# A change to a kernel

A Trainium2 kernel in raw Bass for eight cores. Each change is traced through the code before it is run; then its result is given, and at the end why.

## The inputs

From the reference program:

~~~python
D_MODEL = 1024
BATCH = 8
SEQ = 2048
DEPTH = 1
DEC_BATCH = 128
DEC_SEQ = 4
PAST_LEN = 16384
PAGE_SIZE = 128
N_META = 16
MIX_WIDTH = D_MODEL
POOL_WIDTH = MIX_WIDTH // 2
POOL_WINDOWS = (2, 4, 8, 16)
POOL_GROUPS = len(POOL_WINDOWS)
POOL_GC = POOL_WIDTH // POOL_GROUPS
POOL_CTX = max(POOL_WINDOWS) - 1
MLSTM_WIDTH = MIX_WIDTH - POOL_WIDTH
N_HEADS = 4
HEAD_DIM = MLSTM_WIDTH // N_HEADS
CHUNK = 64
D_FF = 4 * D_MODEL
EPS = 1e-6
IN_COLS = POOL_WIDTH + 4 * MLSTM_WIDTH + 2 * N_HEADS
kernel_name = "hymba_pool_mlstm_decoder_step"
def setup_inputs(seed: int = 0) -> dict:
    key = jax.random.key(seed)
    ks = jax.random.split(key, 20)
    f32 = jnp.float32
    nrm = lambda k, s, sc: jax.random.normal(k, s, f32) * sc
    b_forget = jnp.linspace(3.0, 6.0, N_HEADS)[None, :] + nrm(ks[9], (DEPTH, N_HEADS), 0.1)
    b_input = nrm(ks[10], (DEPTH, N_HEADS), 0.1)
    return {
        'x_prompt': nrm(ks[0], (BATCH, SEQ, D_MODEL), 1.0),
        'x_sample': nrm(ks[1], (DEC_BATCH, DEC_SEQ, D_MODEL), 1.0),
        'state_pool': nrm(ks[2], (DEPTH, DEC_BATCH, POOL_CTX, POOL_WIDTH), 1.0),
        'state_C': nrm(ks[3], (DEPTH, DEC_BATCH, N_HEADS, HEAD_DIM, HEAD_DIM), 0.3),
        'state_n': nrm(ks[4], (DEPTH, DEC_BATCH, N_HEADS, HEAD_DIM), 0.3),
        'state_m': nrm(ks[5], (DEPTH, DEC_BATCH, N_HEADS), 0.5),
        'meta_tokens': nrm(ks[6], (N_META, D_MODEL), 1.0),
        'norm1': 1.0 + nrm(ks[7], (DEPTH, D_MODEL), 0.05),
        'w_in': nrm(ks[8], (DEPTH, D_MODEL, IN_COLS), D_MODEL ** -0.5),
        'b_gate': jnp.concatenate([b_input, b_forget], axis=-1),
        'w_pool': nrm(ks[11], (DEPTH, POOL_GROUPS, POOL_GC, POOL_GC), POOL_GC ** -0.5),
        'pool_scale': 1.0 + nrm(ks[12], (DEPTH, POOL_WIDTH), 0.1),
        'head_gain': 1.0 + nrm(ks[13], (DEPTH, N_HEADS, HEAD_DIM), 0.05),
        'w_out': nrm(ks[14], (DEPTH, MIX_WIDTH, D_MODEL), MIX_WIDTH ** -0.5),
        'norm2': 1.0 + nrm(ks[15], (DEPTH, D_MODEL), 0.05),
        'w_up': nrm(ks[16], (DEPTH, D_MODEL, D_FF), D_MODEL ** -0.5),
        'w_down': nrm(ks[17], (DEPTH, D_FF, D_MODEL), D_FF ** -0.5),
        'norm_f': 1.0 + nrm(ks[18], (D_MODEL,), 0.05),
    }
~~~

## The kernel

This version passes the check below. Parts that the changes do not touch are left out, as marked.

~~~python
import numpy as np
import concourse.bass as bass
import concourse.mybir as mybir
from contextlib import ExitStack
from concourse.bass_utils import run_bass_kernel_spmd
F32 = mybir.dt.float32
BF16 = mybir.dt.bfloat16
ALU = mybir.AluOpType
AF = mybir.ActivationFunctionType
NCORES = 8
D = 1024
SEQ = 2048
NT = 16
# ... lines 14 to 17 left out
QSC = float(128 ** -0.5)
# ... lines 19 to 25 stand in the diff
S_SLOT = 13
for _t in range(NT):
    _n = _t + 2
# ... lines 29 to 35 stand in the diff
        M_SEQ += [('nv', SAMP), ('nt', SAMP)]
# ... lines 37 to 40 left out
NM = {k: n for n, k in enumerate(M_SEQ)}
N0 = {k: n for n, k in enumerate(T0_SEQ)}
N1 = {k: n for n, k in enumerate(T1_SEQ)}
# ... lines 44 to 50 left out
SD = {w: n + 1 for n, w in enumerate(['wsm0', 'wsm1', 'wsm2', 'wsm3', 'kwm', 'kws', 'qss', 'n1a', 'pr0', 'pr1', 'pr2', 'pr3',
                                      'dn', 'zs0', 'zs1', 'zs2', 'zs3', 'd1', 'd2', 'd3', 'r2', 's1', 's3',
# ... lines 53 to 59 stand in the diff
FILL = {}
for _t in range(NT):
# ... lines 62 to 71 left out
for _t in range(NT):
# ... lines 73 to 76 left out
UP_SAMP = 112
UP_P7 = 116
U_ALL = 132
def pair_block(m):
    return (m // 16, m % 16) if m < UP_SAMP else (7, m - UP_P7)
# ... lines 82 to 96 stand in the diff
    nc = bass.Bass("TRN2", target_bir_lowering=False, dynamic_dma_scratch_size=4096)
    te, se, ve, ge, sy = nc.tensor, nc.scalar, nc.vector, nc.gpsimd, nc.sync
    def din(name, shape):
        return nc.dram_tensor(name, list(shape), F32, kind="ExternalInput").ap()
    def dout(name, shape):
        return nc.dram_tensor(name, list(shape), F32, kind="ExternalOutput").ap()
    xp = din("xp", [SEQ, D]); xs = din("xs", [64, D]); meta = din("meta", [16, D])
    spool = din("spool", [128, 4 * 16 * 19])
# ... lines 105 to 109 left out
    yp = dout("yp", [SEQ, D]); ys = dout("ys", [64, D])
    pool_p = dout("pool_p", [128, 4, 15]); C_p = dout("C_p", [128, 4, 129]); m_p = dout("m_p", [4, 1])
    pool_s = dout("pool_s", [128, 4 * 16 * 19]); C_s = dout("C_s", [128, 64, 128])
    n_s = dout("n_s", [128, 64]); m_s = dout("m_s", [4, 16])
    x2d = nc.dram_tensor("x2d", [17 * 128, D], F32, kind="Internal").ap()
# ... lines 115 to 121 stand in the diff
        off = {}
        def sb(name, shape, dt=F32, at=None):
            n = 1
            for s in shape[1:]:
                n *= s
            size = n * (4 if dt == F32 else 2)
            o = base[0] if at is None else at
            t = nc.alloc_sbuf_tensor_at(name, list(shape), dt, offset=o, align_bytes=2 if dt == BF16 else 4)
            if at is None:
                base[0] = o + ((size + 31) // 32) * 32
            assert o + size <= top, (name, o + size)
            off[name] = o
            return t
# ... lines 135 to 138 left out
        def S(name):
            if name not in sems:
                sems[name] = es.enter_context(nc.semaphore("s_" + name))
            return sems[name]
# ... lines 143 to 149 left out
        hgB = sb("hgB", [128, 512]); gcols = sb("gcols", [128, 21])
# ... lines 151 to 154 left out
        xt = [sb("xt%d" % i, [128, D]) for i in range(4)]
        stat = sb("stat", [128, 12]); st1, st2, stf = stat[:, 0:2], stat[:, 2:4], [stat[:, 4 + 4 * i:8 + 4 * i] for i in range(2)]
        xn2T = [sb("xn2T%d" % i, [128, 8, 256], BF16) for i in range(2)]
        rr = [sb("rr%d" % i, [128, 512]) for i in range(2)]
        ast = [sb("ast%d" % i, [128, 2, 4, 128], BF16) for i in range(2)]
        vtS = sb("vtS", [80, 4, 130], BF16); ktm = sb("ktm", [80, 4, 128], BF16); wsm = sb("wsm", [80, 17, 4])
        decS = sb("decS", [128, 4, 16]); qss = sb("qss", [128, 4, 64], BF16); PtS = sb("PtS", [64, 4, 64], BF16)
        numC = sb("numC", [128, 4, 64]); Zs = sb("Zs", [128, 4, 64], BF16); ogs = sb("ogs", [64, 512])
        colS = sb("colS", [80, 12]); colSw = sb("colSw", [64, 20]); C0b = sb("C0b", [128, 8, 128], BF16)
# ... lines 164 to 167 left out
        kT = [sb("kT%d" % i, [128, 4, 128], BF16) for i in range(2)]
        vt = [sb("vt%d" % i, [128, 4, 130], BF16) for i in range(2)]
        og = [sb("og%d" % i, [128, 512]) for i in range(2)]
        utile = [sb("utile%d" % i, [128, 4, 143]) for i in range(2)]
        Wa = sb("Wa", [128, 4, 143]); Wb = sb("Wb", [128, 3, 143])
        zt = [sb("zt%d" % i, [128, 4, 128], BF16) for i in range(2)]
        Dt = sb("Dt", [128, 4, 128]); RB = sb("RB", [128, 4, 128])
        gx = [sb("gx%d" % i, [36, 2, 128]) for i in range(2)]; rowsP = sb("rowsP", [4, 5, 128])
# ... lines 176 to 178 left out
        FM = [sb("FM%d" % i, [4, 2, 128]) for i in range(2)]
        colL = [sb("colL%d" % i, [128, 12]) for i in range(3)]; colW = [sb("colW%d" % i, [128, 16]) for i in range(2)]
        dec = [sb("dec%d" % i, [128, 4]) for i in range(2)]
# ... lines 182 to 186 left out
        Us = sb("Us", [128, 64, 19], at=e6); Usa = sb("Usa", [128, 64, 19], at=e6 + 4864); Usb = sb("Usb", [128, 48, 19], at=e6 + 9728)
# ... lines 188 to 191 left out
        Dts = sb("Dts", [64, 4, 64], at=e5); RBs = sb("RBs", [128, 4, 64], at=e5 + 1024); kwm = sb("kwm", [80, 4, 128], BF16, at=e5 + 2048)
        xnTs = sb("xnTs", [128, 8, 80], BF16, at=e5 + 3072); qTs = sb("qTs", [128, 4, 64], BF16, at=e5 + 4352)
        kTs = sb("kTs", [128, 4, 80], BF16, at=e5 + 4864)
        rowsS = sb("rowsS", [4, 5, 128], at=off["xn2T1"]); den8 = sb("den8", [64, 8], at=e5 + 7104)
        pb = ((mix_base + 63) // 64) * 64
# ... lines 197 to 202 stand in the diff
        kz = [sb("kz%d" % i, [64, 4, 128], BF16, at=off['wup2'] + 2048 + 1024 * i) for i in range(2)]
        AA_, EMN_, WS_, MR_, LF_ = range(5)
# ... lines 205 to 207 left out
        def m_bank(w, t):
            return PM[NM[(w, t)] % 2]
        def h4(ap):
# ... lines 211 to 220 stand in the diff
            return 80 if t == SAMP else 128
        def pe_program():
            def free_a(w, t):
                n = NA[(w, t)]
                if n >= 2:
                    te.wait_ge(S('a%d_drained' % (n % 2)), n // 2)
            def filled_a(ins, w, t):
                ins.then_inc(S('a%d_filled' % (NA[(w, t)] % 2)), 1)
            def free_m(w, t):
                n = NM[(w, t)]
                if n >= 2:
                    te.wait_ge(S('m%d_drained' % (n % 2)), n // 2)
            def filled_m(ins, w, t):
                ins.then_inc(S('m%d_filled' % (NM[(w, t)] % 2)), 1)
# ... lines 235 to 248 left out
            def fm(w, t):
                n, X, b = width(t), x_of(t), a_bank(w, t)
                if w == 'q' and t == SAMP:
                    n = 64
                free_a(w, t)
                te.wait_ge(S('w_in_' + w), 16)
                for c in range(4):
                    for k in range(8):
                        ins = te.matmul(b[:, c * 128:c * 128 + n], lhsT=INPROJ[w][:, k, c * 128:(c + 1) * 128], rhs=X[:, k, 0:n],
                                        start=k == 0, stop=k == 7)
                filled_a(ins, w, t)
# ... lines 260 to 289 left out
            def fill(t, place):
                for m in range(M_FIRST[(t, place)], M_FIRST[(t, place)] + FILL[t][place]):
                    up(m)
# ... lines 293 to 319 left out
            def state(t):
# ... lines 321 to 325 left out
                else:
                    te.wait_ge(S('t1_drained'), N1[('kT', t)] + 1)
                K_, V_ = (kwm, vtS) if t == SAMP else (kw, vt[t % 2])
                for w, h0 in (('c01', 0), ('c23', 2)):
                    free_m(w, t)
# ... lines 331 to 336 stand in the diff
                free_a('pool', t)
# ... lines 338 to 388 left out
            te.wait_ge(S('a%d_drained' % (NA[('k', SAMP)] % 2)), NA[('k', SAMP)] // 2 + 1)
            for h in range(4):
                ins = te.transpose(out=T1[0:80, h * 128:(h + 1) * 128], in_=kTs[:, h, :], identity=ident_bf[:])
            ins.then_inc(S('t1_filled'), 1)
# ... lines 393 to 402 stand in the diff
# ... lines 403 to 427 left out
            for t in range(NT):
# ... lines 429 to 434 left out
# ... lines 435 to 440 stand in the diff
                if n < NT:
# ... lines 442 to 450 stand in the diff
# ... lines 451 to 488 left out
            for n in range(17):
                t = DOWN[n]
                rows_ = 64 if t == SAMP else 128
                av = a_view(n)
                for half in range(2):
                    d = 2 * n + half
# ... lines 495 to 504 stand in the diff
                if 2 <= n < 10:
                    sample_state(n - 2)
        def a_view(n):
            if DOWN[n] == SAMP:
                return aTl[n % 3][:].rearrange("p f c -> p (f c)")[:, 0:2048].rearrange("p (f c) -> p f c", c=64)
            return aTl[n % 3][:]
        def act_program():
            def A(out, in_, func, **kw):
                return se.activation(out=out, in_=in_, func=func, **kw)
            def own(ins):
                own.n += 1
                return ins.then_inc(S('act'), 1)
            own.n = 0
            def after_own(ins):
                ins._wait_ge(S('act'), own.n)
                return ins
# ... lines 521 to 525 left out
            def m_filled(w, t):
                n = NM[(w, t)]
                se.wait_ge(S('m%d_filled' % (n % 2)), n // 2 + 1)
            def m_drained(ins, w, t):
                ins.then_inc(S('m%d_drained' % (NM[(w, t)] % 2)), 1)
# ... lines 531 to 545 left out
            def softplus(t):
                n = width(t)
                g_ = gx_of(t)
                se.wait_ge(S('gate'), NG[('TT', t)])
                own(A(g_[32:36, 1, 0:n], g_[32:36, 1, 0:n], AF.Exp, scale=-1.0))
                after_own(A(g_[32:36, 1, 0:n], g_[32:36, 1, 0:n], AF.Ln, bias=1.0)).then_inc(S('softplus'), 1)
# ... lines 552 to 558 stand in the diff
                se.wait_ge(S('u_filled'), m + 1)
                if m >= 2:
                    se.wait_ge(S('sq_done'), m - 1)
                A(rr[m % 2][:], PU[m % 2][:], AF.Relu).then_inc(S('rr_full'), 1)
            def fill(t, place):
                for m in range(M_FIRST[(t, place)], M_FIRST[(t, place)] + FILL[t][place]):
                    relu(m)
# ... lines 566 to 591 left out
            def o_gate(t):
                n = 64 if t == SAMP else 128
                o_ = ogs if t == SAMP else og[t % 2]
                c = NA[('o', t)]
                se.wait_ge(S('a%d_drained' % (c % 2)), c // 2 + 1)
                own(A(o_[0:n, :], o_[0:n, :], AF.Ln, bias=1.0))
# ... lines 598 to 616 stand in the diff
                if t == S_SLOT + 1:
                    se.wait_ge(S('samp'), SD['mh3'])
                for w, h0 in (('n01', 0), ('n23', 2)):
                    m_filled(w, t)
                    m_drained(A(numS[:, h0:h0 + 2, :], m_bank(w, t)[:, 0:258].rearrange("p (h t) -> p h t", h=2), AF.Copy), w, t)
# ... lines 622 to 660 left out
            A(decr[:, :], rowsS[:, MR_, 0:64].rearrange("h (j t) -> h j t", t=4)[:, :, 3], AF.Exp, scale=-1.0).then_inc(S('decr'), 1)
            gate_exps(SAMP)
            v_evict(1)
# ... lines 664 to 680 stand in the diff
            se.wait_ge(S('spool_in'), 16)
# ... lines 682 to 685 left out
# ... lines 686 to 692 stand in the diff
# ... lines 693 to 696 left out
            for t in range(NT):
# ... lines 698 to 705 left out
                if n < NT:
                    u_evict(n)
                    gate_exps(n)
                head_rstd(t, 128, colW[t % 2])
                fill(t, 'u')
                if n < NT:
# ... lines 712 to 720 stand in the diff
# ... lines 721 to 739 left out
# ... lines 740 to 746 stand in the diff
# ... lines 747 to 750 left out
                after_own(A(s_[0:rows_, 1:2], s_[0:rows_, 1:2], AF.Exp, scale=-0.5)).then_inc(S('frstd'), 1)
        def dve_program():
# ... lines 753 to 786 left out
            def m_filled(w, t):
                n = NM[(w, t)]
                ve.wait_ge(S('m%d_filled' % (n % 2)), n // 2 + 1)
            def m_drained(ins, w, t):
                ins.then_inc(S('m%d_drained' % (NM[(w, t)] % 2)), 1)
            def m_drained_wait(w, t):
                n = NM[(w, t)]
                ve.wait_ge(S('m%d_drained' % (n % 2)), n // 2 + 1)
# ... lines 795 to 823 left out
            def gate_samp():
# ... lines 825 to 850 left out
                gate(after_gate(tt(rows[:, WS_, 0:n], rows[:, AA_, 0:n], rows[:, LF_, 0:n], ALU.subtract)), 'WSA', SAMP)
# ... lines 852 to 868 stand in the diff
                gate(after_gate(ts(rows[:, AA_, :], rows[:, AA_, :], Mc, ALU.subtract)), 'AAr', t)
# ... lines 870 to 882 left out
            def pt(t):
                m_filled('qk', t)
                ve.wait_ge(S('dt_ready'), t + 1)
                if t >= 1:
                    m_filled('n23', t - 1)
# ... lines 888 to 904 stand in the diff
                    o_ = a[:, 0, :, :].rearrange("p f c -> p (f c)")
                    rr_ = rr[m % 2][:]
                tt(o_, rr_, rr_, ALU.mult).then_inc(S('sq_done'), 1)
            def fill(t, place):
                for m in range(M_FIRST[(t, place)], M_FIRST[(t, place)] + FILL[t][place]):
                    square(m)
# ... lines 911 to 979 left out
# ... lines 980 to 986 stand in the diff
            ve.wait_ge(S('t1_filled'), N1[('kT', SAMP)] + 1)
# ... lines 988 to 993 stand in the diff
                m_drained(ve.tensor_copy(out=Cf[:, h0:h0 + 2, :], in_=m_bank(w, SAMP)[:, 0:258].rearrange("p (h t) -> p h t", h=2)), w, SAMP)
            m_filled('qk', SAMP)
            ve.wait_ge(S('dts_ready'), 2)
            m_drained(tt(PtS[:], h4(m_bank('qk', SAMP)[:])[0:64, :, 0:64], Dts[:], ALU.mult), 'qk', SAMP)
            c = NA[('q', SAMP)]
# ... lines 999 to 1005 stand in the diff
# ... lines 1006 to 1009 left out
            m_drained(after_samp(tt(n1s[:], n1s[:], m_bank('n1', SAMP)[:, 0:64].rearrange("p (h j) -> p h j", h=4), ALU.add)), 'n1', SAMP)
            m_filled('den', SAMP)
            m_drained(ve.tensor_copy(out=den8[:], in_=m_bank('den', SAMP)[0:64, 0:8]), 'den', SAMP)
# ... lines 1013 to 1021 left out
            for t in range(NT):
# ... lines 1023 to 1032 left out
                if n < NT:
# ... lines 1034 to 1039 stand in the diff
                mix_heads(t)
# ... lines 1041 to 1084 left out
            def sample_state(e):
                C_ = C0f[e % 3]
                ve.wait_ge(S('c0f%d' % (e % 3)), 16 * (e // 3 + 1))
                for jj in range(2):
                    j = 2 * e + jj
                    ve.wait_ge(S('cs_filled'), j + 1)
                    for h in range(4):
                        ins = stt(C_[:, jj * 4 + h, :], C_[:, jj * 4 + h, :], decS[:, h, j:j + 1], PS[j % 2][:, h * 128:(h + 1) * 128],
# ... lines 1093 to 1102 stand in the diff
                    ve.wait_ge(S('d_filled'), d + 1)
                    tt(xh, xh, PS[2 + d % 4][0:rows_, :], ALU.add).then_inc(S('d_drained'), 1)
# ... lines 1105 to 1110 left out
        def pool_program():
# ... lines 1112 to 1127 left out
            def window_sums(t):
# ... lines 1129 to 1140 left out
                tt(Wb[:, 2, 15:143], Wa[:, 3, 15:143], Wa[:, 3, 7:135], ALU.add)._wait_ge(S('sums'), 3 * t + 3).then_inc(S('win_sums'), 1)
            def context(t):
                n = NA[('u', t - 1)]
                ge.wait_ge(S('a%d_drained' % (n % 2)), n // 2 + 1)
                if t >= 2:
# ... lines 1146 to 1152 stand in the diff
                n = NA[('q', t)]
                ge.wait_ge(S('a%d_drained' % (n % 2)), n // 2 + 1)
# ... lines 1155 to 1184 left out
            pset(ge.memset(vt[0][:, :, 128:130], 1.0), 'vt0')
# ... lines 1186 to 1192 stand in the diff
            weights(w_out_sb[:, 4:8, :].rearrange("p k c -> p (k c)"), w_out_d[1], 'w_out1')
# ... lines 1194 to 1208 left out
            for t in range(NT):
# ... lines 1210 to 1224 left out
                if t == 1:
                    ge.wait_ge(S('samp'), SD['zs3'])
                    n = NA[('o', SAMP)]
                    ge.wait_ge(S('a%d_filled' % (n % 2)), n // 2 + 1)
# ... lines 1229 to 1236 stand in the diff
                if t == 0:
# ... lines 1238 to 1255 left out
            for j in range(16):
                if j >= 2:
                    ge.wait_ge(S('cs_filled'), j - 1)
                tt(kz[j % 2][:], ktm[0:64, :, :], wsm[0:64, j, :].unsqueeze(2).to_broadcast([64, 4, 128]), ALU.mult).then_inc(S('kz_ready'), 1)
        def sp_program():
            def dma(out, in_, sem):
                sy.dma_start(out=out, in_=in_, allow_slow_non_contiguous=True).then_inc(S(sem), 16)
            def x_load(i):
# ... lines 1264 to 1275 stand in the diff
                sy.wait_ge(S('a%d_drained' % (c % 2)), c // 2 + 1)
                dma(x2d[r0:r0 + n, :], xt[i % 4][0:n, :], 'x2o%d' % (i % 4))
            def x2_free(i):
                sy.wait_ge(S('x2o%d' % (i % 4)), 16 * (i // 4 + 1))
                sy.wait_ge(S('xn_ready'), N0[('x2', SAMP if i == 16 else i)] + 1)
# ... lines 1281 to 1361 stand in the diff
            n = NG[('MPR', NT - 1)]
            sy.wait_ge(S('gate'), n)
            dma(m_p, mpr, 'm_p')
# ... lines 1365 to 1371 stand in the diff
                    sy.wait_ge(S('d_filled'), 2 * (n - 2))
                if t == SAMP:
                    sy.wait_ge(S('ast0_out'), 16 * 30)
# ... lines 1375 to 1398 stand in the diff
                dma(C0f[e][:], sC[:, 8 * e:8 * e + 8, :], 'c0f%d' % e)
            for n in range(17):
                if n + 3 < 17:
# ... lines 1402 to 1417 stand in the diff
                    dma(C_s[:, 8 * e:8 * e + 8, :], C0f[e % 3][:], 'cs_out%d' % (e % 3))
# ... lines 1419 to 1421 left out
            sy.wait_ge(S('m_p'), 16)
# ... lines 1423 to 1495 left out
~~~

## The check

Each version is built for the chip and then run in the instruction-level simulator with its race detector on. The run must end, and the outputs must be finite and agree with the reference within bounds. A version can fail by a data race, a semaphore race, a deadlock, NaN or inf, wrong values, a read of memory that it has not written, or a refusal by the build. The simulator fills memory that was never written with NaN and refuses most reads of bytes that still belong to an earlier tile. The race detector takes semaphore waits and drains, with what follows from them, as order. Queue order serves between TensorE's matmuls and transposes, except in the row-tile case below; on another engine it does not order a compute instruction's write after an earlier compute instruction's read, whatever the distance. It also counts as data races, when nothing orders them, two engines on one PSUM bank and 32-partition quadrant, reads included; two matmuls from different row tiles of one tiling mode into one bank and quadrant; and two Pool instructions in which different Q7 cores both read or both write the same 16 partitions, the cores being counted from each operand's start partition. A wait on an engine's compute instruction covers its earlier compute instructions. Most reads of SBUF or PSUM bytes last written under another tensor's name are refused, padding included.

## Change 1, to the kernel above

~~~diff
--- before.py
+++ after.py
@@ -19,7 +19,9 @@
 SAMP = 'S'
 A_SEQ = [('g', SAMP), ('k', SAMP), ('g', 0), ('k', 0), ('g', 1), ('k', 1), ('v', SAMP), ('v', 0), ('v', 1),
          ('q', SAMP), ('q', 0), ('q', 1), ('u', SAMP), ('u', 0), ('u', 1), ('o', SAMP), ('o', 0), ('o', 1)]
-M_SEQ = [('c01', SAMP), ('c23', SAMP), ('qk', SAMP), ('n1', SAMP), ('den', SAMP)]
+M_SEQ = [('cl', SAMP), ('rb', SAMP), ('ds', SAMP), ('cl', 0), ('rb', 0), ('c01', SAMP), ('c23', SAMP), ('qk', SAMP), ('n1', SAMP),
+         ('den', SAMP)]
+EARLY = 4
 T0_SEQ = [('xn', SAMP), ('xn', 0), ('xn', 1), ('xn', 2)]
 T1_SEQ = [('kT', SAMP)]
 C0_SLOTS = range(3, 11)
@@ -29,7 +31,8 @@
     A_SEQ += [(_w, _n) for _w in 'guqkv' if _n < NT]
     A_SEQ += [('c0', _t - 3)] if _t in C0_SLOTS else []
     A_SEQ += [('pool', _t)] + ([('o', _n)] if _n < NT else []) + [('out0', _t), ('out1', _t)]
-    M_SEQ += [(_w, _t) for _w in ('qk', 'n01', 'n23', 'c01', 'c23')]
+    M_SEQ += [(_w, _t) for _w in ('qk', 'n01', 'n23')] + ([('cl', _t + 1), ('rb', _t + 1)] if _t + 1 < EARLY else [])
+    M_SEQ += [(_w, _t) for _w in ('c01', 'c23')]
     T0_SEQ += ([('xn', _t + 3)] if _t + 3 < NT else []) + [('x2', _t)]
     T1_SEQ += [('kT', _t), ('mh', _t)]
     if _t == S_SLOT:
@@ -53,7 +56,7 @@
                                       'mh0', 'mh1', 'mh2', 'mh3'])}
 PSET = {w: n + 1 for n, w in enumerate(['id0', 'ident_bf', 'wg0', 'wga', 'wgb', 'idf0', 'ident_f', 'zeros4', 'mc0', 'mc1', 'mc2',
                                         'maskb', 'ones_bf', 'ones_f', 'vtS', 'vt0', 'vt'])}
-DOWN = list(range(8)) + [SAMP] + list(range(8, 16))
+DOWN = [14, 15] + list(range(8)) + [SAMP] + list(range(8, 14))
 def ev(t):
     return 1 if t == SAMP else t + 2
 PLACES = ('g', 'u', 'k', 'mh', 'out', 'tr', 'x2')
@@ -82,15 +85,14 @@
 def stored_with(m):
     if m < UP_SAMP:
         return m // 2, m % 2
-    if m < UP_P7:
-        return 56 + m - UP_SAMP, 0
-    return 60 + (m - UP_P7) // 2, (m - UP_P7) % 2
+    return 56 + m - UP_SAMP, 0
 def groups_for(i):
     if i < 56:
         return 2 * i + 2
-    if i < 60:
-        return UP_SAMP + i - 55
-    return UP_P7 + 2 * (i - 60) + 2
+    return UP_SAMP + i - 55
+def x_loads(n):
+    b = (n + 2) % 4
+    return (6 if b == 0 else 5) + (n - (2, 3, 4, 5)[b]) // 4
 def ssq_of(t):
     return 15 if t == SAMP else t + 1 + (t > S_SLOT)
 def build_nc():
@@ -115,7 +117,6 @@
     aTd = nc.dram_tensor("aTd", [16, 128, 32, 128], BF16, kind="Internal").ap()
     aTs = nc.dram_tensor("aTs", [128, 32, 64], BF16, kind="Internal").ap()
     rowsd = nc.dram_tensor("rowsd", [17, 4, 4, 128], F32, kind="Internal").ap()
-    decd = nc.dram_tensor("decd", [4, 16], F32, kind="Internal").ap()
     with ExitStack() as es:
         base = [((nc.sbuf_base + 63) // 64) * 64]
         top = 229344
@@ -197,6 +198,7 @@
         wdn = [sb("wdn%d" % u, [128, 4, D], BF16, at=(off['wk'], off['wv'], off['wq'], off['wu'], off['wo'], pb, off['w_out_sb'],
                                                         off['w_out_sb'] + 8192)[u]) for u in range(8)]
         aTl = [sb("aTl%d" % i, [128, 32, 128], BF16, at=pb + 8192 * (i + 1)) for i in range(3)]
+        aT7 = sb("aT7", [128, 2, 32, 128], BF16, at=pb + 8192)
         assert pb + 4 * 8192 <= mix_free
         C0f = [sb("C0f%d" % i, [128, 8, 128], at=off['wup0'] + 4096 * i) for i in range(3)]
         gfB = sb("gfB", [128, D], at=off['wup0'] + 3 * 4096); junk = sb("junk", [128, D], BF16, at=off['wup2'])
@@ -211,10 +213,10 @@
             return ap.rearrange("p (h t) -> p h t", h=4)
         def x_of(t):
             return xnTs if t == SAMP else xnT[t % 2]
+        def rows_in(t):
+            return rowsS if t == SAMP or (t < EARLY and t % 2) else rowsP
         def gx_of(t):
             return gxS if t == SAMP else gx[t % 2]
-        def rows_of(t):
-            return rowsS if t == SAMP else rowsP
         def before(t):
             return S_SLOT if t == SAMP else SAMP if t == S_SLOT + 1 else t - 1
         def width(t):
@@ -331,6 +333,20 @@
                     for h in (h0, h0 + 1):
                         ins = te.matmul(m_bank(w, t)[:, (h - h0) * 129:(h - h0 + 1) * 129], lhsT=K_[:, h, :], rhs=V_[:, h, 0:129])
                     filled_m(ins, w, t)
+            def row_columns(t):
+                n, rows = width(t), rows_in(t)
+                free_m('cl', t)
+                te.wait_ge(S('gate_exps'), ev(t))
+                te.wait_ge(S('pset'), PSET['ident_f'])
+                for q, r in enumerate((AA_, EMN_, WS_)):
+                    ins = te.transpose(out=m_bank('cl', t)[0:n, 4 * q:4 * q + 4], in_=rows[:, r, 0:n], identity=ident_f[0:4, 0:4])
+                filled_m(ins, 'cl', t)
+            def row_spread(t):
+                n, rows = (64 if t == SAMP else 128), rows_in(t)
+                free_m('rb', t)
+                for h in range(4):
+                    ins = te.matmul(m_bank('rb', t)[:, h * 128:h * 128 + n], lhsT=ident_f[0:4, h:h + 1].to_broadcast([4, 128]), rhs=rows[:, MR_, 0:n])
+                filled_m(ins, 'rb', t)
             def pool_mm(t):
                 n = 64 if t == SAMP else 128
                 Z = Zs if t == SAMP else zt[t % 2]
@@ -393,10 +409,19 @@
             tm('v', SAMP)
             tm('v', 0)
             tm('v', 1)
+            row_columns(SAMP)
+            row_spread(SAMP)
+            free_m('ds', SAMP)
+            te.wait_ge(S('decr'), 1)
+            for h in range(4):
+                ins = te.matmul(m_bank('ds', SAMP)[:, h * 16:h * 16 + 16], lhsT=ident_f[0:4, h:h + 1].to_broadcast([4, 128]), rhs=decr[:, :])
+            filled_m(ins, 'ds', SAMP)
             fm('q', SAMP)
+            fm('q', 0)
+            row_columns(0)
+            row_spread(0)
+            fm('q', 1)
             state(SAMP)
-            fm('q', 0)
-            fm('q', 1)
             n = NA[('q', SAMP)]
             te.wait_ge(S('a%d_drained' % (n % 2)), n // 2 + 1)
             free_m('qk', SAMP)
@@ -435,6 +460,9 @@
                 if n < NT:
                     fm('u', n)
                 fill(t, 'u')
+                if t + 1 < EARLY:
+                    row_columns(t + 1)
+                    row_spread(t + 1)
                 state(t)
                 if t == S_SLOT + 1:
                     xn_tr('x2', SAMP, 64)
@@ -442,9 +470,9 @@
                     fm('q', n)
                     fm('k', n)
                     tm('v', n)
-                fill(t, 'k')
                 if t in C0_SLOTS:
                     sample_c0(t - 3)
+                fill(t, 'k')
                 pool_mm(t)
                 mixh_tr(t)
                 if n < NT:
@@ -495,10 +523,13 @@
                     b = PS[2 + d % 4]
                     if d >= 4:
                         te.wait_ge(S('d_drained'), d - 3)
-                    te.wait_ge(S('aT%d' % (n % 3)), 16 * (n // 3 + 1))
+                    if n >= 2:
+                        te.wait_ge(S('aT%d' % (n % 3)), 16 * (n // 3 + (n % 3 == 2)))
                     for f in range(32):
                         if n == 0 and half == 0 and f % 4 == 0:
                             te.wait_ge(S('w_dn%d' % (f // 4)), 16)
+                        if n == 0 and half == 0 and f % 2 == 0:
+                            te.wait_ge(S('sq_done'), UP_P7 + f // 2 + 1)
                         ins = te.matmul(b[0:rows_, :], lhsT=av[:, f, 0:rows_], rhs=wdn[f // 4][:, f % 4, half * 512:(half + 1) * 512],
                                         start=f == 0, stop=f == 31)
                     ins.then_inc(S('d_filled'), 1)
@@ -552,7 +583,7 @@
             def gate_exps(t):
                 n = width(t)
                 se.wait_ge(S('gate'), NG[('ms', t)] if t == SAMP else NG[('MNEG', t)])
-                rows = rows_of(t)
+                rows = rows_in(t)
                 A(rows[:, EMN_, 0:n], rows[:, LF_, 0:n], AF.Exp)
                 A(rows[:, WS_, 0:n], rows[:, WS_, 0:n], AF.Exp).then_inc(S('gate_exps'), 1)
             def relu(m):
@@ -598,19 +629,34 @@
                 after_own(A(o_[0:n, :], o_[0:n, :], AF.Exp, scale=-1.0)).then_inc(S('og_raw'), 1)
             def decays(t):
                 c = colL[t % 3]
-                se.wait_ge(S('rb'), 16 * (t + 1))
-                se.wait_ge(S('cl%d' % (t % 3)), 16 * (t // 3 + 1))
+                if t < EARLY:
+                    m_filled('rb', t)
+                    n = NM[('cl', t)]
+                    se.wait_ge(S('m%d_drained' % (n % 2)), n // 2 + 1)
+                else:
+                    se.wait_ge(S('rb'), 16 * (t - EARLY + 1))
+                    se.wait_ge(S('cl%d' % (t % 3)), 16 * ((t - EARLY) // 3 + 1))
                 if t >= 1:
                     n = NM[('qk', t - 1)]
                     se.wait_ge(S('m%d_drained' % (n % 2)), n // 2 + 1)
-                for h in range(4):
-                    ins = A(Dt[:, h, :], RB[:, h, :], AF.Exp, scale=-1.0, bias=c[:, h:h + 1])
-                ins.then_inc(S('dt_exp'), 1)
                 if t >= 2:
                     n = NM[('c23', t - 2)]
                     se.wait_ge(S('m%d_drained' % (n % 2)), n // 2 + 1)
-                own(A(RB[:], RB[:], AF.Exp, scale=-1.0)._wait_ge(S('dt_exp'), t + 1))
-                after_own(A(dec[t % 2][:], RB[:, :, 127], AF.Copy)).then_inc(S('inter'), 1)
+                if t < EARLY:
+                    if t >= 1:
+                        se.wait_ge(S('qs_ready'), t)
+                    own(A(RB[:], h4(m_bank('rb', t)[:]), AF.Exp, scale=-1.0))
+                    seen = own.n
+                    for h in range(4):
+                        ins = A(Dt[:, h, :], m_bank('rb', t)[:, h * 128:(h + 1) * 128], AF.Exp, scale=-1.0, bias=c[:, h:h + 1])
+                    m_drained(ins, 'rb', t)
+                    A(dec[t % 2][:], RB[:, :, 127], AF.Copy)._wait_ge(S('act'), seen).then_inc(S('inter'), 1)
+                else:
+                    for h in range(4):
+                        ins = A(Dt[:, h, :], RB[:, h, :], AF.Exp, scale=-1.0, bias=c[:, h:h + 1])
+                    ins.then_inc(S('dt_exp'), 1)
+                    own(A(RB[:], RB[:], AF.Exp, scale=-1.0)._wait_ge(S('dt_exp'), t - EARLY + 1))
+                    after_own(A(dec[t % 2][:], RB[:, :, 127], AF.Copy)).then_inc(S('inter'), 1)
             def num_evict(t):
                 if t >= 1:
                     se.wait_ge(S('mixh_ready'), t)
@@ -664,17 +710,20 @@
             a_filled('q', SAMP)
             a_drained(A(qTs[:], h4(a_bank('q', SAMP)[:])[:, :, 0:64], AF.Copy, scale=QSC), 'q', SAMP)
             gate_exps(0)
+            m_filled('rb', SAMP)
+            n = NM[('cl', SAMP)]
+            se.wait_ge(S('m%d_drained' % (n % 2)), n // 2 + 1)
+            bS = h4(m_bank('rb', SAMP)[:])
+            A(RBs[:], bS[:, :, 0:64], AF.Exp, scale=-1.0).then_inc(S('inters'), 1)
+            for h in range(4):
+                ins = A(Dts[:, h, :], bS[0:64, h, 0:64], AF.Exp, scale=-1.0, bias=colS[0:64, h:h + 1])
+            m_drained(ins, 'rb', SAMP)
             q_evict(0)
+            decays(0)
             q_evict(1)
-            gate_exps(1)
             se.wait_ge(S('samp'), SD['kws'])
             A(ktm[:], h4(T1[0:80, 0:512]), AF.Copy).then_inc(S('t1_drained'), 1)
-            se.wait_ge(S('colS'), 16)
-            se.wait_ge(S('rbs'), 16)
-            for h in range(4):
-                ins = A(Dts[:, h, :], RBs[0:64, h, :], AF.Exp, scale=-1.0, bias=colS[0:64, h:h + 1])
-            ins.then_inc(S('dts_exp'), 1)
-            A(RBs[:], RBs[:], AF.Exp, scale=-1.0)._wait_ge(S('dts_exp'), 1).then_inc(S('inters'), 1)
+            gate_exps(1)
             cb(0)
             a_filled('u', SAMP)
             uS = h4(a_bank('u', SAMP)[:])
@@ -686,7 +735,6 @@
             a_drained(A(utile[0][:, :, 0:15], uS[:, :, 65:80], AF.Copy), 'u', SAMP)
             u_evict(0)
             u_evict(1)
-            decays(0)
             o_exp(SAMP)
             o_exp(0)
             o_exp(1)
@@ -712,9 +760,10 @@
                     q_evict(n)
                 if t < NT - 1:
                     cb(t + 1)
-                    decays(t + 1)
                 if n < NT:
                     v_evict(n)
+                if t < NT - 1:
+                    decays(t + 1)
                 fill(t, 'k')
                 mixt(t)
                 if n < NT:
@@ -740,7 +789,7 @@
             for m in range(M_SEAM, U_ALL):
                 relu(m)
             for n in range(17):
-                i = 17 + n
+                i = n + 2
                 rows_ = 64 if DOWN[n] == SAMP else 128
                 s_ = stf[n % 2]
                 se.wait_ge(S('d_drained'), 2 * n + 2)
@@ -852,17 +901,23 @@
                 gate(after_gate(stt(rows[:, LF_, 0:n], fm[:, 0, 0:n], -1.0, fm[:, 1, 0:n], ALU.mult, ALU.subtract)), 'MNEG', SAMP)
                 gate(after_gate(ts(msr[:, :], r3(rows[:, LF_, 0:64])[:, :, 3], -1.0, ALU.mult)), 'ms', SAMP)
             def gate_rows(t):
-                rows, g_, fm, pf = rowsP, gx[t % 2], FM[t % 2], FM[1 - t % 2]
+                rows, g_, fm, pf = rows_in(t), gx[t % 2], FM[t % 2], FM[1 - t % 2]
                 c = 79 if t == 0 else 127
                 Fc, Mc = pf[:, 0, c:c + 1], pf[:, 1, c:c + 1]
                 ve.wait_ge(S('softplus'), ev(t))
                 if t >= 1:
                     ve.wait_ge(S('gate_exps'), ev(t) - 1)
+                if 1 <= t <= EARLY:
+                    m_filled('rb', SAMP if t == 1 else t - 2)
+                if t == 1:
+                    ve.wait_ge(S('decr'), 1)
+                if t == EARLY + 1:
+                    m_filled('rb', EARLY - 2)
                 gate(stt(rows[:, LF_, :], g_[32:36, 0, :], 0.0, g_[32:36, 1, :], ALU.min, ALU.subtract), 'LF', t)
                 gate(after_gate(ve.tensor_tensor_scan(out=fm[:, 0, :], data0=rows[:, LF_, :], data1=zeros4, initial=Fc,
                                                       op0=ALU.add, op1=ALU.add)), 'FF', t)
-                if t >= 1:
-                    ve.wait_ge(S('rows_out'), 16 * (ev(t) - 1))
+                if t > EARLY:
+                    ve.wait_ge(S('rows_out'), 16 * (t - EARLY))
                 gate(after_gate(tt(rows[:, AA_, :], g_[0:4, 0, :], fm[:, 0, :], ALU.subtract)), 'AA', t)
                 gate(after_gate(ve.tensor_tensor_scan(out=fm[:, 1, :], data0=rows[:, AA_, :], data1=rows[:, AA_, :], initial=Mc,
                                                       op0=ALU.max, op1=ALU.max)), 'MM', t)
@@ -888,17 +943,31 @@
                 m_drained(tt(Pt[:], h4(m_bank('qk', t)[:]), Dt[:], ALU.mult), 'qk', t)
             def kw_(t):
                 ve.wait_ge(S('t1_filled'), N1[('kT', t)] + 1)
-                ve.wait_ge(S('cl%d' % (t % 3)), 16 * (t // 3 + 1))
+                if t < EARLY:
+                    m_drained_wait('cl', t)
+                else:
+                    ve.wait_ge(S('cl%d' % (t % 3)), 16 * ((t - EARLY) // 3 + 1))
                 if t >= 1:
                     m_filled('c23', t - 1)
                 tt(kw[:], h4(T1[:, 0:512]), colL[t % 3][:, 8:12].unsqueeze(2).to_broadcast([128, 4, 128]), ALU.mult).then_inc(S('t1_drained'), 1)
+            def columns(t):
+                m_filled('cl', t)
+                if t >= 3:
+                    ve.wait_ge(S('inter'), t - 2)
+                m_drained(ve.tensor_copy(out=colL[t % 3][:], in_=m_bank('cl', t)[:, 0:12]), 'cl', t)
             def square(m):
                 ve.wait_ge(S('rr_full'), m + 1)
                 i, half = stored_with(m)
                 a = ast[i % 2]
-                if half == 0 and i >= 2:
+                if m == UP_P7:
+                    ve.wait_ge(S('pool_p'), 16)
+                if half == 0 and i >= 2 and m < UP_P7:
                     ve.wait_ge(S('ast%d_out' % (i % 2)), 16 * (i // 2))
-                if m < UP_SAMP or m >= UP_P7:
+                if m >= UP_P7:
+                    c = m - UP_P7
+                    o_ = aT7[:, :, 2 * c:2 * c + 2, :].rearrange("p t f c -> p f t c")
+                    rr_ = rr[m % 2][:].rearrange("p (f t c) -> p f t c", f=2, t=2)
+                elif m < UP_SAMP:
                     o_ = a[:].rearrange("p t f c -> p f t c")[:, 2 * half:2 * half + 2, :, :]
                     rr_ = rr[m % 2][:].rearrange("p (f t c) -> p f t c", f=2, t=2)
                 else:
@@ -980,7 +1049,9 @@
             k_evict(1)
             gate_samp()
             gate_rows(0)
-            ve.wait_ge(S('colS'), 16)
+            m_filled('cl', SAMP)
+            m_drained(ve.tensor_copy(out=colS[:], in_=m_bank('cl', SAMP)[0:80, 0:12]), 'cl', SAMP)
+            m_drained_wait('cl', SAMP)
             ve.wait_ge(S('pset'), PSET['mc2'])
             for h in range(4):
                 samp(ts(wsm[:, :, h], maskcols[:, :], colS[:, 8 + h:9 + h], ALU.mult), 'wsm%d' % h)
@@ -988,6 +1059,9 @@
             kS = h4(T1[0:80, 0:512])
             samp(after_samp(tt(kwm[:], kS, wsm[:, 16, :].unsqueeze(2).to_broadcast([80, 4, 128]), ALU.mult)), 'kwm')
             samp(tt(kws[:], kS[0:64], colS[0:64, 8:12].unsqueeze(2).to_broadcast([64, 4, 128]), ALU.mult), 'kws')
+            m_filled('ds', SAMP)
+            m_drained(ve.tensor_copy(out=decS[:], in_=m_bank('ds', SAMP)[:, 0:64].rearrange("p (h j) -> p h j", h=4)), 'ds', SAMP)
+            columns(0)
             gate_rows(1)
             for w, h0 in (('c01', 0), ('c23', 2)):
                 m_filled(w, SAMP)
@@ -999,7 +1073,7 @@
             ve.wait_ge(S('a%d_drained' % (c % 2)), c // 2 + 1)
             ve.wait_ge(S('inters'), 1)
             samp(tt(qss[:], qTs[:], RBs[:], ALU.mult), 'qss')
-            ve.wait_ge(S('decS_in'), 16)
+            m_drained_wait('ds', SAMP)
             n0v = n0f.rearrange("p (j h) -> p h j", h=4)
             samp(tt(n1s[:], n0v, decS[:], ALU.mult), 'n1a')
             ve.wait_ge(S('samp'), SD['qss'])
@@ -1034,6 +1108,8 @@
                     gate_rows(n)
                 head_scale(t)
                 fill(t, 'u')
+                if t + 1 < EARLY:
+                    columns(t + 1)
                 cf(t)
                 if t == S_SLOT + 1:
                     xn2t(SAMP)
@@ -1093,10 +1169,11 @@
                                   ALU.mult, ALU.add)
                     ins.then_inc(S('cs_drained'), 1)
             for n in range(17):
-                i = 17 + n
+                i = n + 2
                 rows_ = 64 if DOWN[n] == SAMP else 128
                 x_ = xt[i % 4][0:rows_, :]
-                ve.wait_ge(S('x%d' % (i % 4)), 16 * (i // 4 + 1))
+                if n >= 2:
+                    ve.wait_ge(S('x%d' % (i % 4)), 16 * x_loads(n))
                 for half in range(2):
                     d = 2 * n + half
                     xh = x_[:, half * 512:(half + 1) * 512]
@@ -1146,7 +1223,11 @@
                     ge.wait_ge(S('zt_ready'), t - 1)
                 ge.tensor_copy(out=utile[t % 2][:, :, 0:15], in_=utile[(t - 1) % 2][:, :, 128:143]).then_inc(S('ctx'), 1)
             def mask(t):
-                ge.wait_ge(S('dt_exp'), t + 1)
+                if t < EARLY:
+                    n = NM[('rb', t)]
+                    ge.wait_ge(S('m%d_drained' % (n % 2)), n // 2 + 1)
+                else:
+                    ge.wait_ge(S('dt_exp'), t - EARLY + 1)
                 keep(Dt[:], [[0, 4], [1, 128]], ALU.is_ge, 0, -1).then_inc(S('dt_ready'), 1)
             def queries(t):
                 ge.wait_ge(S('inter'), t + 1)
@@ -1186,7 +1267,8 @@
             pset(ge.memset(vt[1][:, :, 128:130], 1.0), 'vt')
             weights(w_pool_sb[:].rearrange("p g c -> p (g c)"), w_pool_d, 'w_pool')
             weights(w_out_sb[:, 0:4, :].rearrange("p k c -> p (k c)"), w_out_d[0], 'w_out0')
-            ge.wait_ge(S('dts_exp'), 1)
+            n = NM[('rb', SAMP)]
+            ge.wait_ge(S('m%d_drained' % (n % 2)), n // 2 + 1)
             D4 = Dts[:].rearrange("p h (j t) -> p h j t", t=4)
             keep(D4, [[0, 4], [-4, 16], [0, 4]], ALU.is_ge, 0, 1).then_inc(S('dts_ready'), 1)
             keep(D4, [[0, 4], [4, 16], [1, 4]], ALU.is_ge, 0, -1)._wait_ge(S('dts_ready'), 1).then_inc(S('dts_ready'), 1)
@@ -1229,8 +1311,6 @@
                     ge.wait_ge(S('pool_s'), 16)
                     ge.wait_ge(S('n_s'), 16)
                     ge.wait_ge(S('m_s'), 16)
-                    ge.wait_ge(S('decd_out'), 16)
-                    ge.wait_ge(S('rows_out'), 16)
                     up_block(5)
                     up_block(6)
                     up_block(7)
@@ -1264,12 +1344,12 @@
                 b = xt[i % 4]
                 if i < NT:
                     dma(b[:], xp[128 * i:128 * i + 128, :], 'x%d' % (i % 4))
-                elif i == NT:
+                else:
                     dma(b[0:64, :], xs[:, :], 'x%d' % (i % 4))
-                else:
-                    t = DOWN[i - 17]
-                    r0, n = (2048, 64) if t == SAMP else (128 * t, 128)
-                    dma(b[0:n, :], x2d[r0:r0 + n, :], 'x%d' % (i % 4))
+            def x2_load(n):
+                t = DOWN[n]
+                r0, rows_ = (2048, 64) if t == SAMP else (128 * t, 128)
+                dma(xt[(n + 2) % 4][0:rows_, :], x2d[r0:r0 + rows_, :], 'x%d' % ((n + 2) % 4))
             def x2_store(t):
                 i, r0, n = (16, 2048, 64) if t == SAMP else (t, 128 * t, 128)
                 c = NA[('out1', t)]
@@ -1281,81 +1361,72 @@
             def a_store(i):
                 a = ast[i % 2]
                 sy.wait_ge(S('sq_done'), groups_for(i))
-                if i < 56 or i >= 60:
-                    g, j = (i // 8, i % 8) if i < 56 else (7, i - 60)
+                if i < 56:
+                    g, j = i // 8, i % 8
                     dma(aTd[2 * g:2 * g + 2, :, 4 * j:4 * j + 4, :].rearrange("t p f c -> p t f c"), a[:], 'ast%d_out' % (i % 2))
                 else:
                     j = i - 56
                     dma(aTs[:, 8 * j:8 * j + 8, :], a[:, 0, :, :].rearrange("p f c -> p (f c)").rearrange("p (f c) -> p f c", c=64),
                         'ast%d_out' % (i % 2))
             def rows_out(t):
-                n = width(t)
                 sy.wait_ge(S('gate_exps'), ev(t))
-                dma(rowsd[ev(t) - 1].rearrange("q h t -> h q t")[:, :, 0:n], rows_of(t)[:, 0:4, 0:n], 'rows_out')
+                dma(rowsd[t].rearrange("q h t -> h q t"), rowsP[:, 0:4, :], 'rows_out')
             def cols_in(t):
-                if t == SAMP:
-                    sy.wait_ge(S('rows_out'), 16)
-                    dma(colS[:], rowsd[0, 0:3].rearrange("q h t -> t (q h)")[0:80], 'colS')
-                else:
-                    sy.wait_ge(S('rows_out'), 16 * ev(t))
-                    if t >= 3:
-                        sy.wait_ge(S('tail'), 6 * (t - 3) + 2)
-                        sy.wait_ge(S('t1_drained'), N1[('kT', t - 3)] + 1)
-                        sy.wait_ge(S('dt_exp'), t - 2)
-                    dma(colL[t % 3][:], rowsd[ev(t) - 1, 0:3].rearrange("q h t -> t (q h)"), 'cl%d' % (t % 3))
+                sy.wait_ge(S('rows_out'), 16 * (t - EARLY + 1))
+                sy.wait_ge(S('tail'), 6 * (t - 3) + 2)
+                sy.wait_ge(S('t1_drained'), N1[('kT', t - 3)] + 1)
+                sy.wait_ge(S('inter'), t - 2)
+                dma(colL[t % 3][:], rowsd[t, 0:3].rearrange("q h t -> t (q h)"), 'cl%d' % (t % 3))
             def rb_in(t):
-                sy.wait_ge(S('rows_out'), 16 * ev(t))
-                if t >= 1:
-                    sy.wait_ge(S('qs_ready'), t)
-                    sy.wait_ge(S('inter'), t)
-                dma(RB[:].rearrange("p h t -> p (h t)"), rowsd[ev(t) - 1, 3].rearrange("h t -> (h t)").partition_broadcast(128), 'rb')
+                sy.wait_ge(S('rows_out'), 16 * (t - EARLY + 1))
+                sy.wait_ge(S('qs_ready'), t)
+                sy.wait_ge(S('inter'), t)
+                dma(RB[:].rearrange("p h t -> p (h t)"), rowsd[t, 3].rearrange("h t -> (h t)").partition_broadcast(128), 'rb')
             dma(xt[3][0:64, :], xs[:, :], 'xs_in')
             dma(xt[3][64:80, :], meta[:, :], 'meta_in')
             x_load(0)
             x_load(1)
-            sy.wait_ge(S('decr'), 1)
-            dma(decd, decr[:], 'decd_out')
-            rows_out(SAMP)
-            cols_in(SAMP)
-            dma(RBs[:], rowsd[0, 3].partition_broadcast(128)[:, :, 0:64], 'rbs')
-            sy.wait_ge(S('decd_out'), 16)
-            dma(decS[:].rearrange("p h j -> p (h j)"), decd.rearrange("h j -> (h j)").partition_broadcast(128), 'decS_in')
+            sy.wait_ge(S('w_in_v'), 16)
+            dma(Us[:].rearrange("p a b -> p (a b)"), spool, 'spool_in')
             sy.wait_ge(S('gate'), NG[('ms', SAMP)])
             dma(m_s, msr[:], 'm_s')
-            dma(Us[:].rearrange("p a b -> p (a b)"), spool, 'spool_in')
-            rows_out(0)
-            cols_in(0)
-            rb_in(0)
+            sy.wait_ge(S('w_in_u'), 16)
+            dma(hgB[:], head_gain.partition_broadcast(128), 'hgB_in')
             x_load(2)
-            dma(hgB[:], head_gain.partition_broadcast(128), 'hgB_in')
-            x_load(3)
-            rows_out(1)
-            cols_in(1)
             n = NM[('n1', SAMP)]
             sy.wait_ge(S('m%d_drained' % (n % 2)), n // 2 + 1)
             dma(n_s, n1s[:].rearrange("p h j -> p (h j)"), 'n_s')
+            x_load(3)
             sy.wait_ge(S('us_ready'), 1)
             dma(pool_s, Us[:].rearrange("p a b -> p (a b)"), 'pool_s')
             stored = 0
             for t in range(NT):
-                if t >= 1 and t + 3 <= 18:
+                if t >= 1 and t + 3 <= 16:
                     x2_free(t - 1)
                     x_load(t + 3)
-                if t + 1 < NT:
+                if t == 14:
+                    x2_free(13)
+                    x2_load(3)
+                if EARLY <= t + 1 < NT:
                     rb_in(t + 1)
                 if t == S_SLOT + 1:
                     x2_store(SAMP)
-                if t + 2 < NT:
+                    dma(pool_p, utile[(NT - 1) % 2][:, :, 128:143], 'pool_p')
+                if t == 15:
+                    x2_free(16)
+                    x2_load(2)
+                if EARLY <= t + 2 < NT:
                     rows_out(t + 2)
                 while groups_for(stored) <= M_FIRST[(t, 'u')] + FILL[t]['u']:
                     a_store(stored)
                     stored += 1
-                if t + 2 < NT:
+                if EARLY <= t + 2 < NT:
                     cols_in(t + 2)
                 while groups_for(stored) <= M_FIRST[(t, 'k')] + FILL[t]['k']:
                     a_store(stored)
                     stored += 1
-                x2_store(t)
+                if t < 14:
+                    x2_store(t)
                 while groups_for(stored) <= M_FIRST[(t, 'x2')] + FILL[t]['x2']:
                     a_store(stored)
                     stored += 1
@@ -1365,7 +1436,6 @@
             n = NM[('c23', NT - 1)]
             sy.wait_ge(S('m%d_drained' % (n % 2)), n // 2 + 1)
             dma(C_p, Cf[:], 'C_p')
-            dma(pool_p, utile[(NT - 1) % 2][:, :, 128:143], 'pool_p')
             def a_load(n):
                 t = DOWN[n]
                 if n >= 3:
@@ -1375,24 +1445,18 @@
                     sy.wait_ge(S('ast1_out'), 16 * 30)
                     dma(a_view(n), aTs, 'aT%d' % (n % 3))
                 else:
-                    c = 4 * (t // 2 + 1) if t < 14 else 34
+                    c = 4 * (t // 2 + 1)
                     sy.wait_ge(S('ast0_out'), 16 * c)
                     sy.wait_ge(S('ast1_out'), 16 * c)
                     dma(aTl[n % 3][:], aTd[t], 'aT%d' % (n % 3))
             n = NA[('out1', NT - 1)]
             sy.wait_ge(S('a%d_filled' % (n % 2)), n // 2 + 1)
-            sy.wait_ge(S('rows_out'), 16 * 17)
-            sy.wait_ge(S('pool_p'), 16)
-            a_load(0)
-            a_load(1)
+            sy.wait_ge(S('rows_out'), 16 * (NT - EARLY))
+            sy.wait_ge(S('m_p'), 16)
             a_load(2)
-            x2_free(15)
-            x_load(19)
-            while stored < 68:
+            while stored < 60:
                 a_store(stored)
                 stored += 1
-            x2_free(16)
-            x_load(20)
             sy.wait_ge(S('u_filled'), U_ALL)
             dma(gfB[:], norm_f.partition_broadcast(128), 'gfB_in')
             for e in range(3):
@@ -1402,16 +1466,16 @@
                     a_load(n + 3)
                     if n >= 1:
                         sy.wait_ge(S('y_out%d' % ((n - 1) % 4)), 16 * ((n - 1) // 4 + 1))
-                        x_load(17 + n + 3)
+                        x2_load(n + 3)
                 if 3 <= n < 8:
                     sy.wait_ge(S('cs_out%d' % (n % 3)), 16 * (n // 3))
                     dma(C0f[n % 3][:], sC[:, 8 * n:8 * n + 8, :], 'c0f%d' % (n % 3))
                 t = DOWN[n]
                 sy.wait_ge(S('y_ready'), n + 1)
                 if t == SAMP:
-                    dma(ys, xt[(17 + n) % 4][0:64, :], 'y_out%d' % (n % 4))
-                else:
-                    dma(yp[128 * t:128 * t + 128, :], xt[(17 + n) % 4][:], 'y_out%d' % (n % 4))
+                    dma(ys, xt[(n + 2) % 4][0:64, :], 'y_out%d' % (n % 4))
+                else:
+                    dma(yp[128 * t:128 * t + 128, :], xt[(n + 2) % 4][:], 'y_out%d' % (n % 4))
                 if 2 <= n < 10:
                     e = n - 2
                     sy.wait_ge(S('cs_drained'), 2 * e + 2)
~~~

### Trace

1. The hunks in order:
- M_SEQ gains 'cl', 'rb', 'ds' for SAMP, then 'cl'/'rb' for tiles 0 to 3 (EARLY = 4); tiles 1 to 3 put theirs between 'n23' and 'c01' of the tile before.
- DOWN begins with 14, 15; stored_with, groups_for and x_loads follow; decd goes.
- aT7 `[128, 2, 32, 128]` BF16 at `pb + 8192`.
- rows_in replaces rows_of: rowsS also serves tiles 1 and 3.
- TensorE: row_columns (transposes into an M bank), row_spread (broadcast matmul), the 'ds' matmul; new prologue order; two calls before `state(t)`; fill 'k' after sample_c0; down phase waits on sq_done for n = 0.
- ScalarE: decays reads the PSUM 'rb' bank for t < 4; SAMP likewise; in the loop decays moves after v_evict.
- VectorE: gate_rows waits, columns, colS/decS from PSUM, square into aT7, x waits.
- Pool: mask and Dts waits, two waits dropped. SP: row DMAs only from tile 4, loads and stores reordered.

2. M bank numbering. NM is the index in M_SEQ, bank `NM % 2`. By hand: clS 0, rbS 1, dsS 2, cl0 3, rb0 4, c01S 5, c23S 6, qkS 7, n1S 8, denS 9, qk0 10, n01_0 11, n23_0 12, cl1 13, rb1 14, c01_0 15, c23_0 16. The left-out lines after the `S_SLOT` test cannot alter this prefix. TensorE's visible order agrees: clS, rbS, ds, q0, cl0, rb0, q1, `state(SAMP)`, then qk.

3. Prologue: does it get through? TensorE clS waits gate_exps >= 1, and ScalarE runs `gate_exps(SAMP)` earlier. cl0 (3) needs rbS (1) drained; ScalarE does that after `gate_exps(0)` and after clS is drained by VectorE, which comes after `gate_rows(0)`, itself needing only softplus. rb0 (4) needs ds (2) drained by VectorE after kws; kws needs the kT transposes, issued before the v matmuls. decays(0) needs rb0 filled and cl0 drained by `columns(0)`, which directly follows ds on VectorE. c01S (5) needs cl0; c23S (6) needs rb0, drained in decays(0) ahead of q_evict(1). TensorE's `fm('q', 1)` precedes `state(SAMP)` and needs only an A bank. The prologue flows.

4. rowsS reuse at tile 1: may VectorE overwrite rows still in use? `m_filled('rb', SAMP)` covers rb and, as an earlier TensorE instruction, cl; `ve.wait_ge(S('decr'), 1)` covers ScalarE's read. Tile 2 over tile 0 in rowsP: `m_filled('rb', 0)`. Tile 5 over tile 4: `rows_out` at 16 * (5 - 4) = 16. These close.

5. rowsS lies on xn2T1. Tile 3's last TensorE read is `row_spread(3)` at trip t = 2, ahead of the x2 transposes that would lead to writing xn2T1 for tiles 2 and 3. The VectorE writer's lines are left out; the order through T0's fill is plausible.

6. Loop trip t = 0, TensorE: after fill 'u' come `row_columns(1)` (13) and `row_spread(1)` (14). `free_m('cl', 1)` waits m1_drained >= 6, so n01_0 must be drained; `free_m('rb', 1)` waits m0_drained >= 7, so n23_0 must be drained. num_evict(0) on ScalarE drains both. Both fill.

7. Then `state(0)`: c01_0 is 15, needing cl1 (13) drained by VectorE's `columns(1)`, which comes after head_scale and fill 'u' and before `cf(t)`. That is available.

8. c23_0 is 16: `te.wait_ge(S('a...` has no part here; the line is `te.wait_ge(S('m%d_drained' % (n % 2)), n // 2)`, hence m0_drained >= 8. The even occupants before it are 0, 2, 4, 6, 8, 10, 12, 14: eight drains, the eighth being rb1. Who drains rb1? Only `m_drained(ins, 'rb', t)` in decays(1) on ScalarE.

9. Where does ScalarE reach decays(1)? In trip 0, n = t + 2 = 2, the printed order is: fill 'u', `q_evict(n)`, then `cb(t + 1)`, then `v_evict(n)`, and only then `decays(t + 1)`. Is the q bank of tile 2 filled before TensorE's c23_0? TensorE's order is `state(t)`, then `fm('q', n)`, `fm('k', n)`, `tm('v', n)`. A_SEQ places ('q', 2) once, and that fill is the only one. So ScalarE, evicting q of tile 2, needs a matmul that TensorE issues after `state(0)`, while TensorE inside `state(0)` needs ScalarE's decays(1). The bodies of q_evict, v_evict and cb are left out, but an evict reads the filled A bank, as the printed SAMP form does with `a_filled('q', SAMP)`; cb(1) likewise would take Cf after c23_0.

10. Can a side path raise m0_drained to 8? The occupants after 14 are 16 onward, which are not filled. VectorE's `cf(0)` drains 15 and 16, so it cannot help. The Trainium skill says ScalarE queues are strict FIFO and that TensorE's matmuls go in program order, pulling only LDWEIGHTS ahead; nothing jumps the wait. The cycle is closed: c23_0 → rb1 drained → decays(1) → q_evict(2) → fm('q', 2) → c23_0.

11. Remaining places, briefly. square writes aT7 over the bytes of aTl[0] and aTl[1] (2 × 8192 = 16384 bytes at `pb + 8192`), but `a_view(n)` still returns `aTl[n % 3][:]` for n = 0 and 1. Those bytes are last written under the name aT7, and the check refuses such a read. This is a second fault, in the down phase, much later in the run. x_loads: n = 2 uses buffer 0 with count 6; buffer 0 had tiles 0, 4, 8, 12 and SAMP, five loads, so 6 agrees. n = 0 uses buffer 2 and n = 1 buffer 3 without a load; tiles 14 and 15 were there as residuals, which fits.

12. Forecast: the cycle at trip 0 is met on every schedule, since each link is program order or a counted wait, and it precedes the down phase where the alias read would be refused. The run should stop in a deadlock at tile 0's second state matmul.

Verdict before the run: it deadlocks (chance of passing: 3 in 100).

### Result

The version deadlocked.

~~~text
DeadlockException: Deadlock detected!
simulate(): machine quiescent with 5 timeline(s) still parked — deadlock:
  Core 0: PE waits for ACT, ACT waits for PE.
  Core 0: PE is stuck at I-1659 (EventSemaphore, just before kernel.py:334): s_m0_drained (Sem111) is 7 and must be >= 8. ACT I-9075 (Activation, kernel.py:544) would add 1, but comes 18 instructions after I-9057, where ACT is stuck; 41 more instructions would add to it.
  Core 0: ACT is stuck at I-9057 (EventSemaphore, just before kernel.py:544): s_a0_filled (Sem140) is 10 and must be >= 11. PE I-1695 (Matmult, kernel.py:259) would add 1, but comes 36 instructions after I-1659, where PE is stuck; 70 more instructions would add to it.
  Core 0: DVE is stuck at I-10608 (EventSemaphore, just before kernel.py:821): s_m0_filled (Sem182) is 8 and must be >= 9. PE I-1661 (Matmult, kernel.py:334) would add 1, but comes 2 instructions after I-1659, where PE is stuck; 40 more instructions would add to it.
  Core 0: PL is stuck at I-749 (EventSemaphore, just before kernel.py:1198): s_m0_drained (Sem111) is 7 and must be >= 8. ACT I-9075 (Activation, kernel.py:544) would add 1, but comes 18 instructions after I-9057, where ACT is stuck; 41 more instructions would add to it.
  Core 0: SP is stuck at I-186 (EventSemaphore, just before kernel.py:1342): s_a0_drained (Sem116) is 10 and must be >= 14. ACT I-9060 (Activation, kernel.py:544) would add 1, but comes 3 instructions after I-9057, where ACT is stuck; 70 more instructions would add to it.
~~~

## Trying a fix

Steps 8 to 10 found it: PE at s_m0_drained 7 of 8 is c23_0, ACT at s_a0_filled 10 of 11 is q_evict(2). Tiles 1 to 3 need decays(t + 1) ahead of q_evict. Step 11's a_view slip is mended too.

~~~diff
--- before.py
+++ after.py
@@ -537,4 +537,6 @@
                     sample_state(n - 2)
         def a_view(n):
+            if n < 2:
+                return aT7[:, n, :, :]
             if DOWN[n] == SAMP:
                 return aTl[n % 3][:].rearrange("p f c -> p (f c)")[:, 0:2048].rearrange("p (f c) -> p f c", c=64)
@@ -757,4 +759,6 @@
                 head_rstd(t, 128, colW[t % 2])
                 fill(t, 'u')
+                if t + 1 < EARLY:
+                    decays(t + 1)
                 if n < NT:
                     q_evict(n)
@@ -763,5 +767,5 @@
                 if n < NT:
                     v_evict(n)
-                if t < NT - 1:
+                if EARLY <= t + 1 < NT:
                     decays(t + 1)
                 fill(t, 'k')
~~~

decays(1) now needs only rb1, the cl1 drain before cf(0), the qk_0 drain and queries(0), likely done before n01_0. Each tile still runs decays once, in order. a_view reads tiles 14 and 15 under the name that wrote them, and a_load(3) and a_load(4) wait for those reads. The remaining risk is aT7 over mixer buffers whose last readers stand in left-out lines, and other reuse hidden by the early stop. Chance of passing: 77 in 100.

The patched version passed the check.

The run bears out that the cycle is gone. The patch cures it and keeps the change's PSUM path, though ACT no longer evicts q and v before `decays` for tiles 1 to 3. Moving 'cl' and 'rb' behind 'c23' in `M_SEQ`, with `row_columns` and `row_spread` after `state(t)`, might be another place, but only with `columns(t + 1)` moved behind `cf(t)` on VectorE too: `row_columns(1)` would then wait for the drain of c01_0, which `cf(0)` makes. No run tested it. "likely done before n01_0" guesses at left-out lines. No run tested the `a_view` hunk alone, and the patched version was not run on a chip.

## Why change 1 failed

A fill of a two-bank rotation may count a drain only if the draining engine can reach it without that fill or anything that the filling engine issues after it, directly or through other engines. The rule comes from the code's counted waits and program order; the Trainium skill calls ScalarE strict FIFO and lists unsatisfiable waits as a cause of hangs. Before the change `decays` read RB, filled by a DMA, and drained no M bank. A chip would hang too.

The trace in hindsight. The forecast was right. Steps 8 and 9 decided it, and both hold.

Step 5 rested on left-out lines and ended in "plausible"; the patched version's pass raised no fault there. Step 9 inferred the bodies of q_evict, v_evict and cb; the stuck ACT wait settles q_evict, while v_evict and cb stay unseen. Since ACT got as far as `q_evict(2)` and PE as far as c23_0, step 3's conclusion that the prologue flows is borne out.

The second fault of step 11, reading aTl over bytes written as aT7, was not reached in the failing run. The patched version reads those bytes as `aT7[:, n, :, :]` and passes, but no run has shown the refusal itself.

To carry over. When new users are inserted into a rotation of two PSUM banks, check for each inserted and each later fill that the drain it counts does not stand, in the draining engine's program order, behind a wait that needs, directly or through other engines, that fill or something the filling engine issues after it.
